# A change to a kernel

A Trainium2 kernel in raw Bass. Each change is traced through the code before it is run; then its result is given, and at the end why.

## The inputs

From the reference program:

~~~python
D_MODEL = 1024
BATCH = 1
SEQ = 128
DEPTH = 1
DEC_BATCH = 1
DEC_SEQ = 2048
PAST_LEN = 128
GRID_W = 64
D_MIX = D_MODEL
D_ATT = D_MIX // 2
D_CONV = D_MIX - D_ATT
HEAD_DIM = 64
V_DIM = 2 * HEAD_DIM
N_ATT_HEADS = D_ATT // V_DIM
CONV_W = 3
ROPE_FREQS = HEAD_DIM // 4
ROPE_BASE = 10000.0
Q_BLOCK = 128
EPS = 1e-6
SPLITS = (D_ATT, D_ATT, D_ATT, D_ATT, D_CONV, D_CONV, D_CONV, D_CONV)
D_IN = sum(SPLITS)
kernel_name = "hymba_diffattn_shortconv_dit_step"
_drawn_inputs = setup_inputs
def setup_inputs(seed: int = 0) -> dict:
    key = jax.random.key(seed)
    ks = jax.random.split(key, 20)
    f = jnp.float32
    nrm = lambda k, s, sc: jax.random.normal(k, s, f) * sc
    return {
        "x_prompt": nrm(ks[0], (BATCH, SEQ, D_MODEL), 1.0),
        "x_sample": nrm(ks[1], (DEC_BATCH, DEC_SEQ, D_MODEL), 1.0),
        "cache_k": nrm(ks[2], (DEC_BATCH, DEPTH, PAST_LEN, N_ATT_HEADS, 2, HEAD_DIM), 1.0),
        "cache_v": nrm(ks[3], (DEC_BATCH, DEPTH, PAST_LEN, N_ATT_HEADS, V_DIM), 1.0),
        "c": nrm(ks[4], (DEC_BATCH, D_MODEL), 1.0),
        "c_ctx": nrm(ks[5], (D_MODEL,), 1.0),
        "norm_w": 1.0 + nrm(ks[6], (DEPTH, D_MODEL), 0.02),
        "w_ada": nrm(ks[7], (DEPTH, D_MODEL, 3 * D_MODEL), 0.5 * D_MODEL ** -0.5),
        "b_ada": nrm(ks[8], (DEPTH, 3 * D_MODEL), 0.02),
        "w_in": nrm(ks[9], (DEPTH, D_MODEL, D_IN), D_MODEL ** -0.5),
        "q_norm_w": 1.0 + nrm(ks[10], (DEPTH, HEAD_DIM), 0.02),
        "k_norm_w": 1.0 + nrm(ks[11], (DEPTH, HEAD_DIM), 0.02),
        "lambda_q1": nrm(ks[12], (DEPTH, HEAD_DIM), 0.1),
        "lambda_k1": nrm(ks[13], (DEPTH, HEAD_DIM), 0.1),
        "lambda_q2": nrm(ks[14], (DEPTH, HEAD_DIM), 0.1),
        "lambda_k2": nrm(ks[15], (DEPTH, HEAD_DIM), 0.1),
        "subln_w": 1.0 + nrm(ks[16], (DEPTH, V_DIM), 0.02),
        "conv_w": nrm(ks[17], (DEPTH, CONV_W, D_CONV), CONV_W ** -0.5),
        "conv_b": nrm(ks[18], (DEPTH, D_CONV), 0.02),
        "w_out": nrm(ks[19], (DEPTH, D_MIX, D_MODEL), D_MIX ** -0.5),
    }
def setup_inputs(seed=0):
    import zlib
    import numpy as np
    out = dict(_drawn_inputs(seed))
    spreads = {}
    factors = {'cache_k': 8.0,
     'cache_v': 8.0,
     'norm_w': 2.843,
     'q_norm_w': 8.0,
     'k_norm_w': 2.739,
     'lambda_q1': 8.0,
     'lambda_k1': 4.597,
     'lambda_q2': 64.0,
     'lambda_k2': 8.0,
     'subln_w': 64.0,
     'conv_b': 26.682}
    for name, (base, spread) in spreads.items():
        noise = np.random.default_rng([zlib.crc32(name.encode()), seed]).standard_normal(out[name].shape)
        drawn = base * np.exp(spread * noise) if base else spread * noise
        out[name] = __import__('jax').numpy.asarray(drawn.astype(out[name].dtype))
    for name, factor in factors.items():
        out[name] = (out[name] * factor).astype(out[name].dtype)
    return out
~~~

## The kernel

This version passes the check below. Parts that the changes do not touch are left out, as marked.

~~~python
import math
from contextlib import ExitStack
import numpy as np
import concourse.bass as bass
from concourse import mybir
F32 = mybir.dt.float32
F32R = mybir.dt.float32r
ALU = mybir.AluOpType
ACT = mybir.ActivationFunctionType
AX = mybir.AxisListType
P = 128
D = 1024
# ... lines 13 to 15 left out
KEYS = SAMPLE + CACHE
KCOLS = KEYS + PROMPT
H = 4
HD = 64
N = 512
NG = -(-T // N)
GW = -(-T // (NG * 64)) * 64
GROUPS = [(g * GW, min(GW, T - g * GW)) for g in range(NG)]
TG = NG - 1
SPLIT = SAMPLE - GROUPS[TG][0]
# ... lines 26 to 35 left out
CV = 5
CV_UNITS = CV * NG
# ... lines 38 to 41 left out
PIECES = [(0, 1024), (1024, 1792), (1792, KEYS)]
WIDE = [512, 384, 384]
PARTS = [(1, 1024, 1408), (1, 1408, 1792), (2, 1792, KEYS)]
S_COMB, S_TR, S_PV, S_OUT = 1, 2, 4, 5
# ... lines 46 to 52 stand in the diff
    eng.wait_ge(sem, value)
def hymba_layer(nc, a):
    spill = {}
# ... lines 56 to 59 left out
    with ctx:
# ... lines 61 to 64 left out
        ps = ctx.enter_context(nc.psum_tensor("ps", [P, 8, N], F32))
# ... lines 66 to 83 left out
        stt = sb("stt", [P, 2, 8, 6])
# ... lines 85 to 122 left out
        with ExitStack() as bctx:
            kb = sb("kb", [P, 2, 2, KEYS], F32R, bctx)
            qb = sb("qb", [P, 4, 2, 2, P], F32R, bctx)
            sb("epad", [P, P], F32, bctx)
            e1 = sb("e1", [P, 2, KEYS], F32, bctx)
            e0 = sb("e0", [P, 4, KEYS], F32, bctx)
# ... lines 129 to 213 left out
        stored = sem("stored")
        v_stored = [sem(f"v_stored{i}") for i in range(2)]
        q_stored = [sem(f"q_stored{i}") for i in range(2)]
        aux_stored = sem("aux_stored")
# ... lines 218 to 256 left out
        s_k0 = sem("s_k0")
# ... lines 258 to 261 left out
        pr_v = sem("pr_v")
        pr_a = sem("pr_a")
        s_pair = sem("s_pair")
        s_ctx = sem("s_ctx")
        mx_done = sem("mx_done")
        mxc_done = sem("mxc_done")
        gm_done = sem("gm_done")
        exp_done = sem("exp_done")
# ... lines 270 to 329 left out
        def early_pair(c):
            k0, k1 = PIECES[c]
            both = ps[:, 5:7, :].rearrange("p c n -> p (c n)")
            return both[:, N - WIDE[c]:N - WIDE[c] + k1 - k0]
        def early_third(m):
            return ps[:, (7, 4)[m], 0:WIDE[2]]
# ... lines 336 to 340 left out
        def _(sp):
# ... lines 342 to 372 left out
            for hl, src in ((0, vhi), (1, vlo)):
                sp.dma_start(spill["k"][:, hl, :, T:KCOLS].rearrange("h p t -> p h t"),
                             src.rearrange("p (h t) -> p h t", h=H)).then_inc(stored, 16)
# ... lines 376 to 397 left out
            sp.dma_start(a["new_v"], vout[(TILES - 1) % 2]).then_inc(aux_stored, 16)
            for h in range(H):
                for u in range(QK_UNITS):
# ... lines 401 to 414 left out
                    if u == NG - 1:
                        sp.dma_start(a["new_k"][h], qt1[u % 2][:, SPLIT:n]).then_inc(aux_stored, 16)
# ... lines 417 to 433 left out
            def load_v(head, part):
                j0, j1 = (0, 9) if part == 0 else (9, KT - 1)
                sp.dma_start(vb[:, j0:j1], spill["v"][head, :, j0:j1]).then_inc(s_v[part], 16)
                if part == 1:
                    sp.dma_start(vb[:, KT - 1], a["cache_v"][:, head * P:(head + 1) * P]).then_inc(s_v[part], 16)
            def load_prompt():
                for head in range(H):
                    for hl in range(2):
                        for ver in range(2):
                            half = HD * (hl ^ ver)
                            sp.dma_start(f32(qp[half:half + HD, ver, 2 * head:2 * head + 2]),
                                         spill["q"][head, hl, :, SAMPLE:T].rearrange("(m d) t -> d m t", m=2))\
                                .then_inc(s_p, 16)
                        sp.dma_start(f32(kp[HD * hl:HD * hl + HD, head, 0:2 * P].rearrange("p (m t) -> p m t", m=2)),
                                     spill["k"][head, hl, :, SAMPLE:T].rearrange("(m d) t -> d m t", m=2))\
# ... lines 449 to 451 left out
            def load_gate(i):
                f = next(f for f in range(H) if i < GATE_CUT[f + 1])
                if i - GATE_CUT[f] < 2:
                    sp.wait_ge(w_lo, CVC + CV * (f + 1))
# ... lines 456 to 460 left out
            def store_conv(f, tg):
                c0, c1 = behind(tg)
                sp.wait_ge(cvc, 4 + 6 * (NG * f + tg) + 6)
                for hl, src in ((0, chi), (1, clo)):
                    sp.dma_start(spill["cv"][f, hl, :, c0:c1], src[:, 0:c1 - c0]).then_inc(stored, 16)
            def first_keys(k0, k1, c0, done):
                for hl in range(2):
                    sp.dma_start(f32(kb[HD * hl:HD * hl + HD, 0, :, k0:k1]),
                                 spill["k"][0, hl, :, c0:c0 + k1 - k0].rearrange("(m d) t -> d m t", m=2)).then_inc(done, 16)
            for f in range(H):
                c = CVC + CV * f
                for tg in range(NG):
# ... lines 473 to 482 left out
                    sp.wait_ge(z_used, CV0 + CV_UNITS * f + CV * tg + 1)
                    sp.dma_start(spill["ga"][f, :, c0:c0 + n], gs[:, 0:n]).then_inc(aux_stored, 16)
                    if tg == 3 and f + 1 < H:
                        sp.wait_ge(g_done, GATE_CUT[f + 1])
                        load_w(c + 5, 0)
                        load_w(c + 6, 1)
# ... lines 489 to 495 stand in the diff
                            sp.wait_ge(stored, 32 + 32 * NG * f)
                            for i in range(2):
# ... lines 498 to 506 stand in the diff
                            for hl in range(2):
                                for k0, k1, kc in ((0, SAMPLE - PIECES[2][0], PIECES[2][0]), (SAMPLE - PIECES[2][0], WIDE[2], T)):
                                    sp.dma_start(f32(kb[HD * hl:HD * hl + HD, 1, :, k0:k1]),
# ... lines 510 to 512 left out
                            load_prompt_v()
            sp.wait_ge(z_mm, ALL)
            first_keys(GROUPS[TG][0], SAMPLE, GROUPS[TG][0], s_k)
            first_keys(SAMPLE, KEYS, T, s_k)
# ... lines 517 to 525 stand in the diff
            def load_att(tg):
                c0, n = GROUPS[tg]
                wait(sp, c_lo, 4 * tg)
                for i in range(2):
                    sp.wait_ge(att_stored[i], 16 * (ITS - 4 + min(4, (c0 + n + 4 * P - 1) // (4 * P))))
                if tg == TG:
# ... lines 532 to 536 left out
            def load_mix(tg):
                c0, n = GROUPS[tg]
                par = tg % 2
                wait(sp, o_mm, DJ * (tg - 1))
# ... lines 541 to 543 left out
            def load_x(tg):
                c0, n = GROUPS[tg]
                par = tg % 2
                wait(sp, o_used, DJ * (tg - 1))
                sp.dma_start(xr[par][:, :, 0:n], a["xT"][:, :, c0:c0 + n]).then_inc(c_x[par], 16)
            for it in range(ITS):
                head = it // 4
                for t in range(4):
                    n = 4 * it + t
# ... lines 553 to 559 stand in the diff
                        load_v(head, 0)
                    if it % 4 == 0 and head > 0 and t == 3:
                        sp.wait_ge(pv_mm, 4 * it)
# ... lines 563 to 568 stand in the diff
                        load_att(0)
            load_mix(0)
            load_gates(0)
# ... lines 572 to 594 left out
        def _(pool):
# ... lines 596 to 599 left out
            def qk_unit(h, u, unit=True, lo=True):
                k = QK_UNITS * h + u
                b = u % 2
                if unit:
# ... lines 604 to 606 left out
                    if u == NG + 1:
                        pool.wait_ge(aux_stored, 16 * (h + 2))
                    pool.wait_ge(z_used, QK0 + k + 1)
                    wait(pool, q_hi, k - 1)
                    wait(pool, q_lo, k - 1)
# ... lines 612 to 634 left out
            def factors(n, t):
                b = t % 2
                pool.wait_ge(rden_done, n + 1)
                pool.tensor_tensor(stt[:, b, 6, 2:4], stt[:, b, 6, 0:2], lamc[:, :], ALU.mult).then_inc(rl_done, 1)
# ... lines 639 to 660 left out
        def _(pe):
            def spread(g):
                pe.wait_ge(dg_ready, g + 1)
                wait(pe, xn_ready, g - 1)
# ... lines 665 to 668 left out
                for i in range(XGROUPS[g][1] // P):
                    mm = pe.matmul(ps[:, 5 + g % 2, i * P:(i + 1) * P], ones, dg[:, g % 2, i], start=True, stop=True)
                mm.then_inc(sum_mm, 1)
            def passes(out, slot_of, rhs_of, parts=None, ready=0, factors=None):
                todo = [(0, 0), (0, 1), (1, 0)]
                for i, (l, r) in enumerate(todo):
# ... lines 675 to 680 left out
                    for j in range(DJ):
                        mm = pe.matmul(out, slot_of(l, j), rhs_of(r, j),
                                       start=(i == 0 and j == 0), stop=(i == 2 and j == DJ - 1))
                mm.then_inc(z_mm, 1)
            pe.wait_ge(s_const, 48)
            def mod_turn(i):
                pe.wait_ge(mod_cp, i + 1)
                for k in range(*ADA[i]):
                    mm = pe.matmul(ps[:, 7, 2 * k:2 * k + 2], modr[:, k * P:(k + 1) * P], sel[:], start=True, stop=True)
                mm.then_inc(mod_tr, 1)
            def columns(out, rhs_of):
                for j in range(DJ):
                    q = 32 * (j % 4)
                    mm = pe.matmul(out[q:q + 32], sc[:, j], rhs_of(j), start=(j < 4), stop=(j >= 4))
# ... lines 695 to 708 left out
            for g in range(XN):
                for t in range(2 * g, min(2 * g + 2, TILES)):
                    wait(pe, z_used, t - 4)
# ... lines 712 to 726 left out
            def qk_unit(h, u, last=True):
# ... lines 728 to 734 left out
                if last:
                    qk_sums(k - 1, (u - 1) % QK_UNITS)
            for u in range(QK_UNITS):
                qk_unit(0, u, last=u > 0)
# ... lines 739 to 741 left out
            def prompt_scores():
                pe.wait_ge(s_p, 16 * 6 * H)
                for m in range(2 * H):
                    for ver in range(2):
                        mm = pe.matmul(ps[:, 5 + m // 4, (m % 4) * P:(m % 4 + 1) * P], qp[:, ver, m],
                                       kp[:, m // 2, (m % 2) * P:(m % 2 + 1) * P],
                                       start=(ver == 0), stop=(ver == 1))
                mm.then_inc(pr_mm, 1)
            def prompt_transposes():
                pe.wait_ge(pr_v, 7)
                for h in range(H):
                    mm = pe.transpose(ps[:, 7, h * P:(h + 1) * P], ap_[:, h * P:(h + 1) * P], ident)
                mm.then_inc(pr_mm, 1)
            def prompt_product():
                pe.wait_ge(pr_a, 2)
                pe.wait_ge(s_vp, 16)
                for h in range(H):
                    mm = pe.matmul(ps[:, 7, h * P:(h + 1) * P], vp[:, h], atp[:, h], start=True, stop=True)
                mm.then_inc(pr_mm, 1)
            def conv_unit(f, tg, s):
                c0, n = GROUPS[tg]
                if tg == 0:
                    pe.wait_ge(w_lo, CVC + CV * f + s + 1)
                pe.wait_ge(z_used, CV0 + CV_UNITS * f + CV * tg + s - 4)
# ... lines 766 to 769 left out
            for i in range(1, CV_UNITS):
                conv_unit(0, i // CV, i % CV)
            with pe.Fori(1, H - 1) as f:
                for i in range(CV_UNITS):
                    conv_unit(f, i // CV, i % CV)
            def scores(it, t, out, m, c):
                k0, k1 = PIECES[c]
                for ver in range(2):
                    for c0 in range(k0, k1, WIDE[c]):
                        c1 = c0 + WIDE[c]
                        keys = kb[:, 0, m, c0:c1] if isinstance(it, int) else \
# ... lines 781 to 791 stand in the diff
                if m == 0:
                    pe.wait_ge(s_k1, 64)
# ... lines 794 to 802 stand in the diff
                    prompt_scores()
                if i == CV * (TG - 1) + 3:
# ... lines 805 to 812 stand in the diff
                    early_thirds(1)
            def transposes(n, t, g):
                j0, cnt = TGROUPS[g]
                if isinstance(n, int) and n == 0 and g == 0:
                    pe.wait_ge(pr_v, 2)
# ... lines 818 to 821 left out
                if g == 1:
                    wait(pe, t_dve, n)
                else:
                    wait(pe, t_act, {0: 4 * n - 1, 2: 4 * n + 1, 3: 4 * n + 2, 4: 4 * n}[g])
                for i in range(cnt):
                    mm = pe.transpose(trbank(g)[:, i * P:(i + 1) * P], e0[:, t, (j0 + i) * P:(j0 + i + 1) * P], ident)
                mm.then_inc(t_mm, 1)
            def product(b, half, part):
                js = (range(0, 9), range(9, KT))[half]
                cut = (0, 2, 4, 6, 9) if half == 0 else (0, 2, 4, 6, 8)
                for i in range(cut[part], cut[part + 1]):
                    mm = pe.matmul(ps[:, 7, b * 2 * P:(b + 1) * 2 * P], vb[:, js[i]], at[:, b, js[i], :],
                                   start=(half == 0 and i == 0), stop=(half == 1 and i == len(js) - 1))
                if part == 3:
                    mm.then_inc(pv_mm, 1)
            def step(it, t, sc=True, tr=True, tr_last=True, pv=True):
                n = 4 * it + t
                for p in range(4):
                    if sc:
                        if p == 0:
                            pe.wait_ge(s_q[t], 64 * (it + 1))
                            if t == 0:
                                pe.wait_ge(s_k, 64 + 64 * (it // 4))
                        if not (isinstance(n, int) and n == 1 and p < 2):
# ... lines 846 to 856 stand in the diff
                        transposes(n - 1 - S_TR, (t - 1 - S_TR) % 4, 4)
                    if pv:
                        half = t % 2
                        b = t // 2
                        if p == 0:
                            pe.wait_ge(s_v[half], (32 if half else 16) * ((it + 3) // 4))
                            if half == 0:
                                pe.wait_ge(t_act, 4 * (n - 3) + 3)
                                wait(pe, att_evac, 2 * it - (2 if t == 0 else 1))
                            else:
                                pe.wait_ge(t_act, 4 * (n - 3))
                                pe.wait_ge(t_dve, n - 3)
                        product(b, half, p)
                    if tr:
# ... lines 871 to 877 stand in the diff
                    n = 4 * it + t
                    if n == S_PV:
                        pe.wait_ge(pr_a, 3)
# ... lines 881 to 884 left out
            def csums(k, n):
# ... lines 886 to 891 left out
                if k < H:
                    pe.wait_ge(exp_done, 4 * NT)
# ... lines 894 to 907 left out
            def out_half(tg, o, half):
# ... lines 909 to 922 left out
                for i, (l, r) in enumerate(((0, 0), (0, 1), (1, 0))):
                    for j in range(H):
                        mm = pe.matmul(ps[:, k % 4, 0:n], wo[:, o, l, j + H * (1 - half)], part[:, r, j, 0:n],
                                       start=(half == 0 and i == 0 and j == 0),
                                       stop=(half == 1 and i == 2 and j == H - 1))
                if half:
                    mm.then_inc(o_mm, 1)
# ... lines 930 to 946 left out
        def _(act):
# ... lines 948 to 951 left out
            act.activation(lamt[:, 2:4], lamt[:, 0:2], ACT.Exp).then_inc(lam_e, 1)
# ... lines 953 to 955 left out
            def v_hi(t):
                act.wait_ge(z_mm, t + 1)
                if t < 2:
                    act.wait_ge(stored, 32)
# ... lines 960 to 976 left out
            def x_root(g):
                if g == 0:
                    act.wait_ge(sum_mm, 1)
                    act.activation(dg[:, 0].rearrange("p i t -> p (i t)"), ps[:, 5, 0:XG], ACT.Sqrt, scale=1.0 / D,
                                   bias=eps[:]).then_inc(std_ready, 1)
# ... lines 982 to 984 left out
                act.activation(xsd[:, g, 0:m], xss[:, g, 0:m], ACT.Sqrt, scale=1.0 / D, bias=eps[:]).then_inc(std_ready, 1)
# ... lines 986 to 1028 left out
            act.wait_ge(aux_stored, 16)
            act.preload_act_table_set("natural_log_exp_and_others")
            def qk_unit(h, u, sq=True, root=True, hi=True):
                k = QK_UNITS * h + u
                b = u % 2
                if sq:
# ... lines 1035 to 1039 left out
                    wait(act, sq_lo, k)
                    act.activation(qsq[:, 0:n], z, ACT.Square).then_inc(sq_all, 1)
                if root:
# ... lines 1043 to 1046 left out
                    act.activation(rs, ps[:, 5 + (XN + u - 1) % 2, 0:n], ACT.Ln, scale=1.0 / HD, bias=eps[:])\
                        .then_inc(ln_ready, 1)
                    act.wait_ge(ln_ready, k)
                    act.activation(rs, rs, ACT.Exp, scale=-0.5).then_inc(std_ready, 1)
                    act.wait_ge(std_ready, XN + k)
                    wait(act, half_vr2, k - 2)
# ... lines 1053 to 1059 left out
                if hi:
                    n = GROUPS[(u - 2) % NG][1]
                    act.wait_ge(zr_ready, 1 + k - 1)
                    if u > 3 or not isinstance(h, int) or h > 0:
# ... lines 1064 to 1081 left out
            def prompt_exp():
                act.wait_ge(pr_v, 2)
                act.activation(ep[:], ep[:], ACT.Exp).then_inc(pr_a, 1)
# ... lines 1085 to 1087 left out
            def prompt_out():
                act.wait_ge(pr_mm, 3)
                act.activation(pro[:], ps[:, 7, :], ACT.Copy).then_inc(pr_a, 1)
# ... lines 1091 to 1096 stand in the diff
                    w_split(0, CV_RAW[s], CV_SLOT[s], {2: 7 + 3 * f, 3: 7 + 2 * f, 4: 8 + 3 * f}[s])
                for tg in range(NG):
                    n = GROUPS[tg][1]
                    for s in range(2):
# ... lines 1101 to 1106 stand in the diff
                        prompt_out()
                    for i in range(GATE_CUT[f] + 2 * tg, min(GATE_CUT[f] + 2 * tg + 2, GATE_CUT[f + 1])):
                        if GATE_ROWS[i][1] < 0:
                            act.wait_ge(s_gate[i % 2], 16 * (i // 2 + 1))
                            wait(act, g_done, i)
                            act.activation(cb[:], raw[:, i % 2].rearrange("p j t -> p (j t)"), ACT.Sigmoid).then_inc(g_sig, 1)
                if not last:
# ... lines 1114 to 1121 left out
            def tr_act(n, t, g):
                j0, cnt = TGROUPS[g]
                act.wait_ge(t_mm, 5 * n + g + 1)
                if g == 0 and t % 2 == 0:
                    wait(act, pv_mm, n - 2)
                act.activation(at[:, t // 2, j0:j0 + cnt, (t % 2) * P:(t % 2 + 1) * P],
                               trbank(g).rearrange("p (j q) -> p j q", j=cnt), ACT.Copy).then_inc(t_act, 1)
            def att_out(it, t):
                pb = t // 2
                act.wait_ge(pv_mm, 4 * it + t + 1 - S_PV)
                wait(act, att_stored[pb], 16 * (it - 1))
                act.activation(atto[:, pb], ps[:, 7, pb * 2 * P:(pb + 1) * 2 * P], ACT.Copy).then_inc(att_evac, 1)
            def att_store(it, t):
# ... lines 1135 to 1138 left out
                if isinstance(it, int):
# ... lines 1140 to 1143 left out
            def scale_first(n, t):
                act.wait_ge(coef_done, n + 1)
                act.activation(e1[:, t % 2, 0:1024], e1[:, t % 2, 0:1024], ACT.Copy,
                               scale=stt[:, t % 2, 7, 3:4]).then_inc(e1a_done, 1)
            def exp_third(n, t, m):
                act.wait_ge(mxc_done, 2 * n + 1 + m)
                dst = e1[:, t % 2] if m else e0[:, t]
                act.activation(dst[:, PIECES[2][0]:KEYS], ps[:, 4, 0:WIDE[2]], ACT.Exp,
                               bias=stt[:, t % 2, 0, 3 * m + 2:3 * m + 3],
                               accum_out=stt[:, t % 2, 1, 3 * m + 2:3 * m + 3]).then_inc(expc_done, 1)
            def factors(n, t):
                b = t % 2
                act.wait_ge(gm_done, n + 1)
                for m in range(2):
                    fm = act.activation(stt[:, b, 3, 3 * m:3 * m + 3], stt[:, b, 0, 3 * m:3 * m + 3], ACT.Exp,
                                        scale=-1.0, bias=stt[:, b, 5, 2 + m:3 + m])
                fm.then_inc(f_done, 1)
            def step(it, t, sc=True, tr=True, tr_last=True, out=True, scale=True, after=False):
                n = 4 * it + t
                b = t % 2
                for p in range(4):
                    m, c = p // 2, p % 2
                    if sc and p == 3:
                        wait(act, a1_ready, n - 1)
# ... lines 1168 to 1172 left out
                    if sc:
                        act.wait_ge(mx_done, 4 * n + p + 1)
                        if p == 0:
                            wait(act, t_mm, 5 * (n - 3))
                        if p == 2:
                            wait(act, a_ready, n - 1)
                        dst = e0[:, t] if m == 0 else e1[:, b]
                        act.activation(dst[:, PIECES[c][0]:PIECES[c][1]], pair(c), ACT.Exp,
                                       bias=stt[:, b, 0, 3 * m + c:3 * m + c + 1],
                                       accum_out=stt[:, b, 1, 3 * m + c:3 * m + c + 1]).then_inc(exp_done, 1)
# ... lines 1183 to 1195 left out
            def square(tg, h):
# ... lines 1197 to 1200 left out
                wait(act, c_y1, k - 3)
# ... lines 1202 to 1205 left out
            def root(tg, h):
# ... lines 1207 to 1210 left out
                act.activation(rs, ps[:, cbank(k), 0:n], ACT.Ln, scale=1.0 / P, bias=eps[:]).then_inc(c_ln, 1)
                act.wait_ge(c_ln, k + 1)
                act.activation(rs, rs, ACT.Exp, scale=-0.5).then_inc(c_std, 1)
# ... lines 1214 to 1217 left out
            def mix_hi(tg, h):
                n = GROUPS[tg][1]
                k = H * tg + h
                act.wait_ge(c_y2, k + 1)
# ... lines 1222 to 1233 stand in the diff
                act.activation((e1 if m else e0)[:, 0, PIECES[2][0]:KEYS], early_third(m), ACT.Exp,
                               bias=stt[:, 0, 0, 3 * m + 2:3 * m + 3],
                               accum_out=stt[:, 0, 1, 3 * m + 2:3 * m + 3]).then_inc(expc_done, 1)
            factors(0, 0)
            act.wait_ge(p_stored, 16)
            for it in range(4):
                for t in range(0 if it else 1, 4):
                    n = 4 * it + t
                    step(it, t, tr=n >= S_TR, tr_last=n > S_TR, out=n >= S_OUT and t % 2 == 1, scale=n >= 1)
                    if WO0 <= n < WO0 + DJ:
                        wo_hi(n - WO0)
# ... lines 1245 to 1265 left out
        def _(dve):
# ... lines 1267 to 1291 left out
            def x_recip(g):
# ... lines 1293 to 1299 left out
                wait(dve, sum_mm, g - 1)
# ... lines 1301 to 1357 left out
            def square_lo(k, u):
# ... lines 1359 to 1361 left out
                wait(dve, sum_mm, XN + k - 1)
                dve.tensor_tensor(qsl[:, u % 2, 0:n], qsq[:, 0:n], f32(qsh[:, u % 2, 0:n]), ALU.subtract)\
                    .then_inc(sq_lo, 1)
            def qk_unit(h, u, ahead=True):
# ... lines 1366 to 1378 left out
                wait(dve, p_t1, k)
                wait(dve, sh_ready, k - 1)
                dve.scalar_tensor_tensor(zn, ps[:, (QK0 + u) % BANKS, 0:n], qks[:, comp:comp + 1], rs,
                                         ALU.mult, ALU.mult).then_inc(z_used, 1)
                wait(dve, zr_ready, k)
# ... lines 1384 to 1412 left out
            def conv_tap(f, tg, i):
                base = 4 + 6 * (NG * f + tg)
                dve.wait_ge(cvc, base + i)
                for seq, o, cols in useq_behind(tg):
                    u = seq[:, o + i:o + i + cols.stop - cols.start]
                    if i == 0:
                        tap = dve.tensor_scalar(cc_[:, cols], u, cw[:, 0:1], cw[:, 3:4], ALU.mult, ALU.add)
                    else:
                        tap = dve.scalar_tensor_tensor(cc_[:, cols], u, cw[:, i:i + 1], cc_[:, cols], ALU.mult, ALU.add)
                tap.then_inc(cvc, 1)
            def conv_gate(f, tg):
                base = 4 + 6 * (NG * f + tg)
                c0, c1 = behind(tg)
                dve.wait_ge(cvc, base + 3)
                dve.tensor_tensor(cc_[:, 0:c1 - c0], cc_[:, 0:c1 - c0], gcb[:, c0:c1], ALU.mult).then_inc(cvc, 1)
            def conv_hi(f, tg):
                base = 4 + 6 * (NG * f + tg)
                c0, c1 = behind(tg)
                dve.wait_ge(cvc, base + 4)
                dve.wait_ge(stored, 32 + 32 * (NG * f + tg))
                dve.tensor_copy(r32(chi[:, 0:c1 - c0]), cc_[:, 0:c1 - c0]).then_inc(cvc, 1)
            def conv_lo(f, tg):
                base = 4 + 6 * (NG * f + tg)
                c0, c1 = behind(tg)
                dve.wait_ge(cvc, base + 5)
                dve.tensor_tensor(r32(clo[:, 0:c1 - c0]), cc_[:, 0:c1 - c0], chi[:, 0:c1 - c0], ALU.subtract)\
                    .then_inc(cvc, 1)
# ... lines 1440 to 1462 left out
            def prompt_max():
                dve.wait_ge(pr_mm, 1)
                dve.tensor_reduce(stp[:, 0], scores_p, AX.X, ALU.max).then_inc(pr_v, 1)
            def prompt_shift():
                dve.wait_ge(pr_v, 1)
                dve.tensor_tensor(maps(ep[:]), scores_p, wide(stp[:, 0]), ALU.subtract).then_inc(pr_v, 1)
            def prompt_den():
                dve.wait_ge(pr_a, 1)
                dve.tensor_reduce(stp[:, 1], maps(ep[:]), AX.X, ALU.add).then_inc(pr_v, 1)
            def prompt_coef():
                dve.wait_ge(pr_v, 3)
                dve.reciprocal(stp[:, 2], stp[:, 1]).then_inc(pr_v, 1)
                dve.wait_ge(pr_v, 4)
                dve.tensor_tensor(stp[:, 3].rearrange("p (h m) -> p h m", m=2),
                                  stp[:, 2].rearrange("p (h m) -> p h m", m=2),
                                  lamc[:].rearrange("p (o m) -> p o m", o=1).to_broadcast([P, H, 2]), ALU.mult)\
                    .then_inc(pr_v, 1)
            def prompt_scale():
                dve.wait_ge(pr_v, 5)
                dve.tensor_tensor(maps(ep[:]), maps(ep[:]), wide(stp[:, 3]), ALU.mult).then_inc(pr_v, 1)
            def prompt_add():
                dve.wait_ge(pr_v, 6)
                dve.tensor_tensor(ap_[:].rearrange("p (h t) -> p h t", h=H), eh[:, :, 0], eh[:, :, 1], ALU.add)\
                    .then_inc(pr_v, 1)
            def early_max(p):
                m, c = p // 2, p % 2
                dve.wait_ge(s_pair, p + 1)
                dve.tensor_reduce(stt[:, 0, 0, 3 * m + c:3 * m + c + 1], early_pair(c), AX.X, ALU.max, negate=True)\
                    .then_inc(mx_done, 1)
            def early_max_third(m):
                dve.wait_ge(s_ctx, m + 1)
                dve.tensor_reduce(stt[:, 0, 0, 3 * m + 2:3 * m + 3], early_third(m), AX.X, ALU.max, negate=True)\
                    .then_inc(mxc_done, 1)
            def both_maxima(n, b):
                dve.wait_ge(mxc_done, 2 * n + 2)
                dve.wait_ge(mx_done, 4 * n + 4)
                dve.tensor_reduce(stt[:, b, 5, 2:4], stt[:, b, 0, :].rearrange("p (m c) -> p m c", m=2), AX.X,
                                  ALU.min).then_inc(gm_done, 1)
            def conv(f, last):
                dve.wait_ge(cvc, 4 + 6 * NG * f)
                dve.tensor_copy(cw[:, 0:4], taps[:, bass.ds(4 * f, 4)]).then_inc(tapped, 1)
                for s in [] if isinstance(f, int) and f == 0 else range(2, CV):
                    w_split(CVC + CV * f + s, CV_RAW[s], CV_SLOT[s])
                for tg in range(NG):
                    c0, n = GROUPS[tg]
                    z0 = CV0 + CV_UNITS * f + CV * tg
                    z = [ps[:, (CV0 + s) % BANKS, 0:n] for s in range(CV)]
# ... lines 1510 to 1515 stand in the diff
                    dve.wait_ge(sig_ready, 2 * (NG * f + tg) + 2)
# ... lines 1517 to 1523 stand in the diff
                    if last and tg == TG - 1:
                        prompt_den()
                        prompt_coef()
# ... lines 1527 to 1540 stand in the diff
                        um = dve.tensor_tensor(seq[:, o + 1:o + 1 + cols.stop - cols.start], z[4][:, cols], ccs[:, cols],
# ... lines 1542 to 1548 stand in the diff
                        w_split(CVC + CV * f + CV + 1, 1, CV_SLOT[1])
                    dve.wait_ge(z_used, z0 + 5)
                    if tg == 0:
                        dve.wait_ge(tapped, f + 1)
                    if not (last and tg == TG):
# ... lines 1554 to 1556 left out
                    if last and tg == 0:
# ... lines 1558 to 1567 left out
            def tr_dve(n, t):
                j0, cnt = TGROUPS[3]
                dve.wait_ge(t_mm, 5 * n + 4)
                if t % 2 == 0:
                    wait(dve, pv_mm, n - 2)
                dve.tensor_copy(at[:, t // 2, j0:j0 + cnt, (t % 2) * P:(t % 2 + 1) * P],
                                trbank(3).rearrange("p (j q) -> p j q", j=cnt)).then_inc(t_dve, 1)
            def combine(n, t):
                k0, k1 = PIECES[0]
                dve.wait_ge(e1a_done, n + 1)
                dve.scalar_tensor_tensor(e0[:, t, k0:k1], e0[:, t, k0:k1], stt[:, t % 2, 7, 0:1],
                                         e1[:, t % 2, k0:k1], ALU.mult, ALU.add).then_inc(a_ready, 1)
# ... lines 1580 to 1583 left out
            def max_third(n, t, m):
                dve.wait_ge(s_ctx, 2 * n + 1 + m)
                dve.tensor_reduce(stt[:, t % 2, 0, 3 * m + 2:3 * m + 3], ps[:, 4, 0:WIDE[2]], AX.X, ALU.max,
                                  negate=True).then_inc(mxc_done, 1)
            def step(it, t, sc=True, den=True, comb=True, tr_last=True):
                n = 4 * it + t
                b = t % 2
                for p in range(4):
# ... lines 1592 to 1594 left out
                    if sc:
                        dve.wait_ge(s_pair, 4 * n + p + 1)
                        if p == 0:
                            wait(dve, coef_done, n - 1)
                        dve.tensor_reduce(stt[:, b, 0, 3 * m + c:3 * m + c + 1], pair(c), AX.X, ALU.max,
# ... lines 1600 to 1614 stand in the diff
                        dve.wait_ge(f_done, n)
                        dve.tensor_tensor(stt[:, 1 - b, 4, :], stt[:, 1 - b, 3, :], stt[:, 1 - b, 1, :], ALU.mult)\
                            .then_inc(fz_done, 1)
                    if p == 0 and den:
                        dve.wait_ge(fz_done, n)
                        dve.tensor_reduce(stt[:, 1 - b, 5, 0:2], three(stt[:, 1 - b, 4, :]), AX.X, ALU.add)\
                            .then_inc(den_done, 1)
                    if p == 0 and den:
                        dve.wait_ge(den_done, n)
# ... lines 1624 to 1629 stand in the diff
                        combine(n - S_COMB, (t - S_COMB) % 4)
            def square_lo(tg, h):
                n = GROUPS[tg][1]
# ... lines 1633 to 1691 left out
            for tg in range(NG):
                c0, n = GROUPS[tg]
                for o in range(DJ):
# ... lines 1695 to 1698 left out
                    wait(dve, o_st[o % 4], 16 * (2 * tg + o // 4))
# ... lines 1700 to 1782 left out
~~~

## The check

Each version is built for the chip and then run in the instruction-level simulator with its race detector on. The run must end, and the outputs must be finite and agree with the reference within bounds. A version can fail by a data race, a semaphore race, a deadlock, NaN or inf, wrong values, a read of memory that it has not written, or a refusal by the build. The simulator fills memory that was never written with NaN and refuses most reads of bytes that still belong to an earlier tile.

## Change 1, to the kernel above

~~~diff
--- before.py
+++ after.py
@@ -46,7 +46,8 @@
 GATE_ROWS = [(v, o) for v in range(2) for o in range(-1, DJ)]
 GATE_CUT = [0, 6, 12, 18, 18]
 NT = H * QT
-WO0 = 5
+WO0 = 7
+LATE = 2
 def wait(eng, sem, value):
     if isinstance(value, int) and value <= 0:
         return
@@ -489,7 +490,7 @@
                     if tg == TG and f + 1 < H:
                         sp.wait_ge(w_lo, c + 6)
                         load_w(c + 7, 0)
-                    if not (f == H - 1 and tg == TG):
+                    if not (f == H - 1 and tg >= TG - 1):
                         store_conv(f, tg)
                     if f == H - 1 and tg < TG:
                         if tg == 0:
@@ -498,9 +499,12 @@
                                 sp.wait_ge(v_stored[i], 16 * ((TILES + 1 - i) // 2))
                                 sp.wait_ge(q_stored[i], 32 * H * QK_UNITS // 2)
                         sp.wait_ge(z_mm, CV0 + CV_UNITS * f + CV * (tg + 1))
+                        wait(sp, s_k0, 32 * tg)
                         first_keys(c0, c0 + n, c0, s_k0)
                         if tg > 0:
                             load_q(tg - 1, 0, (tg - 1) * P)
+                        if tg == TG - 1:
+                            store_conv(f, tg)
                         if tg == 1:
                             sp.wait_ge(w_lo, CHUNKS)
                             sp.wait_ge(g_done, GATE_CUT[H])
@@ -517,9 +521,6 @@
             load_q(3, 0, 3 * P)
             load_v(0, 0)
             load_v(0, 1)
-            store_conv(H - 1, TG)
-            sp.wait_ge(stored, 32 + 32 * H * NG)
-            sp.wait_ge(aux_stored, 16 * (1 + H + H * NG))
             def load_wo(n):
                 wait(sp, c_wlo, n - 1)
                 sp.dma_start(worw[:, n % 2], a["w_out"][n]).then_inc(c_raw[n % 2], 16)
@@ -553,7 +554,7 @@
                     sp.wait_ge(s_pair, 4 * (n + 1))
                     if n == 0:
                         sp.wait_ge(s_ctx, 2)
-                    if it % 4 == 0 and t == 0 and head + 1 < H:
+                    if it % 4 == 0 and t == (2 if it == 0 else 0) and head + 1 < H:
                         load_k(head + 1)
                     if it % 4 == 0 and head > 0 and t == 2:
                         sp.wait_ge(pv_mm, 4 * it - 1)
@@ -563,6 +564,11 @@
                         load_v(head, 1)
                     if it + 1 < ITS:
                         load_q(t, (it + 1) // 4, ((it + 1) % 4) * 4 * P + t * P)
+                    if n == LATE + 6:
+                        store_conv(H - 1, TG)
+                    if n == WO0 + 3:
+                        sp.wait_ge(stored, 32 + 32 * H * NG)
+                        sp.wait_ge(aux_stored, 16 * (1 + H + H * NG))
                     if WO0 - 1 <= n < WO0 - 1 + DJ:
                         load_wo(n - WO0 + 1)
                     if n == NT - 4:
@@ -781,11 +787,20 @@
                             kb[:, bass.ds((it // 4) % 2, 1), m, c0:c1].rearrange("p o t -> p (o t)")
                         mm = pe.matmul(out[:, c0 - k0:c1 - k0], qb[:, t, ver, m], keys, start=(ver == 0), stop=(ver == 1))
                 return mm
+            def early_keys(out, t, m):
+                for ver in range(2):
+                    mm = pe.matmul(out, qb[:, t, ver, m], kb[:, 1, m, 0:WIDE[2]], start=(ver == 0), stop=(ver == 1))
+                return mm
+            def third_scores(it, t, m):
+                out = ps[:, 4, 0:WIDE[2]]
+                return early_keys(out, t, m) if isinstance(it, int) and 4 * it + t == 1 else scores(it, t, out, m, 2)
             def early_scores(p):
                 if p == 0:
                     pe.wait_ge(s_q[0], 64)
+                    pe.wait_ge(s_k0, 32 * (NG - 2))
+                    pe.wait_ge(pr_v, 2)
+                if p == 1:
                     pe.wait_ge(s_k0, 32 * (NG - 1))
-                    pe.wait_ge(pr_v, 2)
                 wait(pe, exp_done, p)
                 scores(0, 0, early_pair(p % 2), p // 2, p % 2).then_inc(s_pair, 1)
             def early_thirds(m):
@@ -794,9 +809,7 @@
                     pe.wait_ge(pr_a, 3)
                 else:
                     pe.wait_ge(z_used, ALL - 2)
-                for ver in range(2):
-                    mm = pe.matmul(early_third(m), qb[:, 0, ver, m], kb[:, 1, m, 0:WIDE[2]], start=(ver == 0), stop=(ver == 1))
-                mm.then_inc(s_ctx, 1)
+                early_keys(early_third(m), 0, m).then_inc(s_ctx, 1)
             for i in range(CV_UNITS):
                 conv_unit(H - 1, i // CV, i % CV)
                 if i == CV * (TG - 1):
@@ -805,8 +818,8 @@
                     prompt_transposes()
                 if i == CV * (TG - 1) + 4:
                     prompt_product()
-                if i > CV * TG:
-                    early_scores(i - CV * TG - 1)
+                if CV * TG <= i < CV * TG + 4:
+                    early_scores(i - CV * TG)
                 if i == CV * TG + 2:
                     early_thirds(0)
                 if i == CV * TG + 4:
@@ -846,11 +859,11 @@
                             pe.wait_ge(exp_done, 4 * n + p - 1)
                         scores(it, t, pair(p % 2), p // 2, p % 2).then_inc(s_pair, 1)
                     if sc and p == 1:
-                        if isinstance(n, int) and n == 1:
+                        if isinstance(n, int) and n == 2:
                             pe.wait_ge(s_k, 64)
                         wait(pe, expc_done, 2 * n)
                         wait(pe, t_act, 4 * (n - S_TR))
-                        scores(it, t, ps[:, 4, 0:WIDE[2]], 0, 2).then_inc(s_ctx, 1)
+                        third_scores(it, t, 0).then_inc(s_ctx, 1)
                     if p == 0 and tr_last:
                         if sc or n == NT:
                             pe.wait_ge(expc_done, 2 * n)
@@ -871,7 +884,7 @@
                         transposes(n - S_TR, (t - S_TR) % 4, p)
                     if sc and p == 2:
                         pe.wait_ge(expc_done, 2 * n + 1)
-                        scores(it, t, ps[:, 4, 0:WIDE[2]], 1, 2).then_inc(s_ctx, 1)
+                        third_scores(it, t, 1).then_inc(s_ctx, 1)
             pe.wait_ge(z_used, ALL)
             for it in range(2):
                 for t in range(0 if it else 1, 4):
@@ -1091,6 +1104,12 @@
                 act.wait_ge(pr_a, 3)
                 act.dma_start(spill["att"][:, :, SAMPLE:T].rearrange("h p t -> p h t"),
                               pro[:].rearrange("p (h t) -> p h t", h=H)).then_inc(p_stored, 16)
+            def early_exp(p):
+                m, c = p // 2, p % 2
+                act.wait_ge(mx_done, p + 1)
+                act.activation((e1 if m else e0)[:, 0, PIECES[c][0]:PIECES[c][1]], early_pair(c), ACT.Exp,
+                               bias=stt[:, 0, 0, 3 * m + c:3 * m + c + 1],
+                               accum_out=stt[:, 0, 1, 3 * m + c:3 * m + c + 1]).then_inc(exp_done, 1)
             def conv(f, last):
                 for s in range(CV - 1 if isinstance(f, int) and f == 0 else 2, CV):
                     act.wait_ge(z_mm, CV0 + CV_UNITS * f - 4 + s)
@@ -1101,6 +1120,8 @@
                         act.wait_ge(z_mm, CV0 + CV_UNITS * f + CV * tg + s + 1)
                         act.wait_ge(z_used, CV0 + CV_UNITS * f + CV * (tg - 1) + s + 1)
                         act.activation(sig[:, s, 0:n], ps[:, (CV0 + s) % BANKS, 0:n], ACT.Sigmoid).then_inc(sig_ready, 1)
+                        if last and tg == TG and s == 0:
+                            early_exp(0)
                     if last and tg == TG - 1:
                         prompt_exp()
                         prompt_hi()
@@ -1222,12 +1243,8 @@
                 wait(act, o_mm, DJ * (tg - 1))
                 act.activation(mixa[tg % 2][:, 0, h, 0:n], cy[:, k % 2, 0:n], ACT.Copy).then_inc(c_hi, 1)
             act.preload_act_table_set("natural_log_exp_and_others")
-            for p in range(4):
-                m, c = p // 2, p % 2
-                act.wait_ge(mx_done, p + 1)
-                act.activation((e1 if m else e0)[:, 0, PIECES[c][0]:PIECES[c][1]], early_pair(c), ACT.Exp,
-                               bias=stt[:, 0, 0, 3 * m + c:3 * m + c + 1],
-                               accum_out=stt[:, 0, 1, 3 * m + c:3 * m + c + 1]).then_inc(exp_done, 1)
+            for p in range(1, 4):
+                early_exp(p)
             act.wait_ge(z_mm, ALL)
             for m in range(2):
                 act.wait_ge(mxc_done, m + 1)
@@ -1510,6 +1527,8 @@
                     dve.wait_ge(sig_ready, 2 * (NG * f + tg) + 1)
                     dve.wait_ge(aux_stored, 16 * (1 + H) + 16 * (NG * f + tg))
                     dve.tensor_tensor(gs[:, 0:n], z[0], sig[:, 0, 0:n], ALU.mult).then_inc(z_used, 1)
+                    if last and tg == TG:
+                        early_max(0)
                     if last and tg == TG - 1:
                         prompt_max()
                         prompt_shift()
@@ -1517,7 +1536,7 @@
                     g = gcb[:, c0:c0 + n]
                     dve.tensor_tensor(g, z[1], sig[:, 1, 0:n], ALU.mult).then_inc(z_used, 1)
                     if last and tg == TG:
-                        early_max(0)
+                        early_max(1)
                     dve.wait_ge(z_mm, z0 + 3)
                     dve.wait_ge(z_used, z0 + 2)
                     dve.tensor_tensor(g, z[2], g, ALU.mult).then_inc(z_used, 1)
@@ -1527,14 +1546,14 @@
                         prompt_scale()
                         prompt_add()
                     if last and tg == TG:
-                        early_max(1)
+                        early_max(2)
                         early_max_third(0)
                     if tg == TG and not last:
                         w_split(CVC + CV * f + CV, 0, CV_SLOT[0])
                     dve.wait_ge(z_mm, z0 + 4)
                     dve.tensor_copy(ccs[:, 0:n], z[3]).then_inc(z_used, 1)
                     if last and tg == TG:
-                        early_max(2)
+                        early_max(3)
                     dve.wait_ge(z_mm, z0 + 5)
                     dve.wait_ge(z_used, z0 + 4)
                     for seq, o, cols in useq(tg):
@@ -1542,7 +1561,6 @@
                                                ALU.mult)
                     um.then_inc(z_used, 1)
                     if last and tg == TG:
-                        early_max(3)
                         early_max_third(1)
                         both_maxima(0, 0)
                     if tg == TG and not last:
@@ -1600,15 +1618,6 @@
                                           negate=True).then_inc(mx_done, 1)
                     if sc and p == 1:
                         max_third(n, t, 0)
-                    if isinstance(n, int) and n == 1 and p < 2:
-                        conv_tap(H - 1, TG, 2 * p)
-                        if p == 0:
-                            conv_tap(H - 1, TG, 1)
-                        else:
-                            conv_gate(H - 1, TG)
-                    if isinstance(n, int) and n == 1 and p == 2:
-                        conv_hi(H - 1, TG)
-                        conv_lo(H - 1, TG)
                     if p == 0 and tr_last:
                         tr_dve(n - 1 - S_TR, (t - 1 - S_TR) % 4)
                     if p == 0 and den:
@@ -1624,6 +1633,14 @@
                         dve.reciprocal(stt[:, 1 - b, 6, 0:2], stt[:, 1 - b, 5, 0:2]).then_inc(rden_done, 1)
                     if p == 3 and sc:
                         both_maxima(n, b)
+                    if p == 1 and isinstance(n, int) and LATE <= n < LATE + 3:
+                        conv_tap(H - 1, TG, n - LATE)
+                    if p == 1 and isinstance(n, int) and n == LATE + 3:
+                        conv_gate(H - 1, TG)
+                    if p == 1 and isinstance(n, int) and n == LATE + 4:
+                        conv_hi(H - 1, TG)
+                    if p == 1 and isinstance(n, int) and n == LATE + 5:
+                        conv_lo(H - 1, TG)
                     if p == 1 and isinstance(n, int) and WO0 < n <= WO0 + DJ:
                         wo_lo(n - WO0 - 1)
                     if p == 2 and comb:
~~~

### Trace

1. The hunks in order.
 - Constants: `WO0` 5→7, `LATE = 2`.
 - SP, last conv head: `store_conv(3, 3)` moves behind `first_keys`/`load_q`, and `wait(sp, s_k0, 32 * tg)` is added. The final store and the waits on `stored` and `aux_stored` leave the prologue.
 - SP step loop: `load_k(1)` moves from n=0 to n=2, the store goes to n=8, and the two waits go to n=10.
 - PE: `early_keys` and `third_scores` read `kb[:, 1, m, 0:384]` for n=1. Early scores run at i=20..23 instead of 21..24. The `s_k` wait moves from n=1 to n=2.
 - ACT: `early_exp(0)` goes inside the last conv group.
 - DVE: each early max goes one unit earlier, and the last conv chunk runs at n=2..7.

2. Numbers. T = 2048 + 128 = 2176, NG = 5, GW = 448, TG = 4. The groups start at 0, 448, 896, 1344 and 1792; the last is 384 wide. PIECES are 0:1024, 1024:1792 and 1792:2176. `CV_UNITS` = 25.

3. Does `s_k0` at an intermediate value mean the right keys have landed? The Trainium skill's DMA page warns that two DMAs in flight on one semaphore can fill a count before the earlier one lands. Each `first_keys` adds 2×16 = 32. With `wait(sp, s_k0, 32 * tg)`, SP issues load 3 only after 96, so 96 can only be loads 0..2. Piece 0 ends at 1024, below load 2's end of 1344, so 96 is enough for p=0. For p=1, keys to 1792 need load 3, and 128 is waited. At tg=0 the helper drops the wait. Within one load the pair is always waited in full. Closed.

4. Does the shifted chain of PE, DVE and ACT close on itself? PE: unit 20, scores 0, unit 21, scores 1 (`exp_done` ≥ 1), unit 22, scores 2 (≥ 2), third 0, unit 23, scores 3 (≥ 3), unit 24, third 1.
 - DVE multiplies unit 20 once sigmoid 0 is done, then `early_max(0)` needs `s_pair` 1, already behind unit 20.
 - ACT does sigmoid s=0, `early_exp(0)` on `mx_done` 1, then sigmoid s=1 on unit 21. Unit 21 does not wait on `exp_done`. Scores 1 gets `exp_done` 1.
 - DVE uses unit 21, then `early_max(1)`. ACT leaves conv (gates 18..18 are empty) and runs `early_exp(1)`, giving `exp_done` 2 for scores 2.
 - DVE uses unit 22, then `early_max(2)` and `early_max_third(0)`; third 0 precedes unit 23 on PE. Then `early_exp(2)`, scores 3, and `early_max(3)` after unit 23.
 - Third 1 waits `ALL - 2`, met by unit 22's use. `both_maxima` gets `mx_done` 4 and `mxc_done` 2.
 No cycle.

5. Are banks 5 and 6 free at i=20? `early_pair` spans columns of banks 5 and 6. Prompt scores used them at i=15; `prompt_max` and `prompt_shift` read them, and scores 0 waits `pr_v` 2. Between pieces, `wait(pe, exp_done, p)` follows max and exp of the earlier piece. Conv units release their own banks through `z_used`. The bank rule on the PSUM page is met.

6. What lies under `e0[:, 0, 0:1024]` when ACT writes it earlier? The tensor it overlays is declared in lines left out. The sizes suggest column-aligned 8704-byte blocks: kb 34816, qb 8192, epad 512, e1 17408, so `e0` starts at 60928 = 7×8704. Columns 0:1024 then belong to groups 0..2, last read by unit 14. `s_pair` 1 comes from a matmul behind unit 20, and matmuls complete in order, so the write is ordered. Piece 1 ends at column 1792 and touches groups up to 3, all before unit 20. Pieces 2 still wait `z_mm` ALL.

7. Is `kb[:, 1, :, 0:384]` overwritten before n=1 reads it? `load_k(1)` is now at n=2, after `s_pair` ≥ 12. That needs n=2's p=3 on PE, behind both n=1 third products. The first reader waits `s_k1` 64, earlier on PE. The four DMAs fill 0:256 from column 1792 and 256:384 from T, the same order as piece 2. The accumulators' key order therefore agrees.

8. Can `s_k` ≥ 64 at n=2, p=1 be met by `load_k`'s increments? `load_k` is issued after `s_pair` 12, which PE reaches only past that wait. The n=1 pieces 0 and 1 need only `s_k0`; n=2's third reads `kb[:, 0, m, 1792:]` after the wait.

9. SP's moved store. `store_conv(3, 3)` waits for `conv_lo(3, 3)`, done on DVE within tg=3; that needs `stored` from (3, 2), issued one trip earlier. No loop. `conv_hi(3, 4)` needs 32 + 32·19 = 640, exactly the stores through (3, 3).

10. The late chunk on DVE: taps at n=2, 3, 4, gate at 5, hi at 6, lo at 7, each on a successive `cvc` value. SP's store at n=8 waits for the last. `wo_lo` starts at n=8 and ends at n=15. `wo_hi` covers 7..14 in ACT's `range(4)`. DVE's calling loop is left out; the old `wo_lo` already needed integer n up to 13, in trip it=3.

11. Did the removed waits guard `load_wo`? `load_wo(0..3)` now run at n=6..9, before `stored` ≥ 672 and `aux_stored` ≥ 400 at n=10; from `load_wo(4)` they are covered. If `worw` or `wo[:, 0:4]` lay over `chi`, that would race with conv work at n=6..7 or with its store. The declarations are left out. One `wo` row is 2·8·128·4 = 8192 bytes, the size of a hi/lo conv weight slot. Placing the wait before row 4 would fit rows 0..3 lying on such slots, dead after `z_mm` ALL. No printed line shows an overlap. Readers of `spill["cv"]` and `spill["ga"]` come after the loop, past both waits.

12. `load_wo(k)` at n=k+6 waits `wo_lo(k-2)`, which DVE does in step k+6, p=1. That step needs scores PE has already issued, since SP's wait on `s_pair` for 4·(n+1), at the top of its step n=k+6, precedes `load_wo(k)`. No hang.

13. Forecast: semaphore counts, banks and the key buffer all close on printed lines. The riskiest new access is n=1's read of `kb[:, 1]`, closed by `load_k` behind `s_pair` 12. The remaining doubt is a data race between rows 0..3 of `wo` (or `worw`) and the late conv buffers, which rests on hidden placement. A pass is expected.

Verdict before the run: it passes the check (chance of passing: 77 in 100).

### Result

The version passed the check. It also gave the right result on a Trainium2 chip.

## Why change 1 passed

A near version failed with a data race:

~~~text
PsumBankConflict: PSUM bank conflict (core 0): DVE READ(ps) and the earlier PE WRITE(ps) both use PSUM bank 5, partitions 0-31, and nothing orders them: the earlier instruction is PE instruction #3877 and engine DVE is only synchronized with PE instructions through #3852.
Prior Instruction I-4659 :  PE Matmult wait:S[s_k0]>=128 out=[dt.float32@ps_set+2688:[[4096, 128], [1, 384]]] in=[dt.float32r@kb_set+1024:[[8704, 128], [1, 384]], dt.float32r@qb_set:[[2048, 128], [1, 128]]] start_tensor_calc=True stop_tensor_calc=False tile_size=(128, 128) tile_position=(0, 0) 
[cut]
~~~

From that version to this one (the hunks that bear on the fault; one other is left out):

~~~diff
--- before.py
+++ after.py
@@ -802,5 +802,5 @@
                 if p == 1:
                     pe.wait_ge(s_k0, 32 * (NG - 1))
-                wait(pe, exp_done, p - 1)
+                wait(pe, exp_done, p)
                 scores(0, 0, early_pair(p % 2), p // 2, p % 2).then_inc(s_pair, 1)
             def early_thirds(m):
@@ -1105,4 +1105,10 @@
                 act.dma_start(spill["att"][:, :, SAMPLE:T].rearrange("h p t -> p h t"),
                               pro[:].rearrange("p (h t) -> p h t", h=H)).then_inc(p_stored, 16)
+            def early_exp(p):
+                m, c = p // 2, p % 2
+                act.wait_ge(mx_done, p + 1)
+                act.activation((e1 if m else e0)[:, 0, PIECES[c][0]:PIECES[c][1]], early_pair(c), ACT.Exp,
+                               bias=stt[:, 0, 0, 3 * m + c:3 * m + c + 1],
+                               accum_out=stt[:, 0, 1, 3 * m + c:3 * m + c + 1]).then_inc(exp_done, 1)
             def conv(f, last):
                 for s in range(CV - 1 if isinstance(f, int) and f == 0 else 2, CV):
@@ -1115,4 +1121,6 @@
                         act.wait_ge(z_used, CV0 + CV_UNITS * f + CV * (tg - 1) + s + 1)
                         act.activation(sig[:, s, 0:n], ps[:, (CV0 + s) % BANKS, 0:n], ACT.Sigmoid).then_inc(sig_ready, 1)
+                        if last and tg == TG and s == 0:
+                            early_exp(0)
                     if last and tg == TG - 1:
                         prompt_exp()
@@ -1236,10 +1244,6 @@
                 act.activation(mixa[tg % 2][:, 0, h, 0:n], cy[:, k % 2, 0:n], ACT.Copy).then_inc(c_hi, 1)
             act.preload_act_table_set("natural_log_exp_and_others")
-            for p in range(4):
-                m, c = p // 2, p % 2
-                act.wait_ge(mx_done, p + 1)
-                act.activation((e1 if m else e0)[:, 0, PIECES[c][0]:PIECES[c][1]], early_pair(c), ACT.Exp,
-                               bias=stt[:, 0, 0, 3 * m + c:3 * m + c + 1],
-                               accum_out=stt[:, 0, 1, 3 * m + c:3 * m + c + 1]).then_inc(exp_done, 1)
+            for p in range(1, 4):
+                early_exp(p)
             act.wait_ge(z_mm, ALL)
             for m in range(2):
~~~

The easiest place to break it was the pair of banks that all four early pieces share. `early_pair(0)` covers all of banks 5 and 6. `early_pair(1)` starts at `N - WIDE[1]` = 128 in bank 5, so it lies inside the same columns. Piece 1's matmul may write there only after DVE's `early_max(0)` and ACT's exponential have read piece 0.

`wait(pe, exp_done, p)` secures that. At p=1 it needs `exp_done` 1, raised by `early_exp(0)`, which waits `mx_done` 1 from `early_max(0)`.

The near version had `wait(pe, exp_done, p - 1)`. At p=1 the value is 0, and the helper drops it. Its message shows a PE write with `wait:S[s_k0]>=128` to element 2688 = 5·512 + 128 of `ps`, 384 wide: the first half of piece 1. The DVE read it conflicts with is likely `early_max(0)`: `s_pair` 1 orders it only behind piece 0's matmuls, while `early_max(1)` would wait `s_pair` 2. That nothing ordered the pair comes from the message; that two engines must not meet in one bank and quadrant comes from the Trainium skill's PSUM page.

Moving `early_exp(0)` into ACT's last conv group raises `exp_done` 1 before the sigmoid of the next unit.

The trace in hindsight. The forecast was right. Step 5 decided it, naming `wait(pe, exp_done, p)` as what separates the pieces in banks 5 and 6; step 4 showed that this wait closes no cycle. The closing step named the `kb[:, 1]` read as riskiest, a different place from the one where the near version failed.



Step 6 guessed the overlay under `e0`. Steps 10, 11 and 12 leaned on left-out lines: DVE's calling loop, the placement of `wo` and `worw`, and the increment of `c_wlo`. The result settles step 11's doubt for this version: rows 0 to 3, loaded before the wait for `stored` 672, raced with nothing in the simulator, and the chip run was right.

To carry over. When successive pieces share PSUM banks and their matmuls are issued earlier, check that the wait before piece p counts the last reader of piece p-1, and work it out at p=1, where a count one too low becomes 0 and the helper drops it.
